# A change to a kernel

A Trainium2 kernel in raw Bass. Each change is traced through the code before it is run; then its result is given, and at the end why.

## The inputs

From the reference program:

~~~python
D_MODEL = 1024
BATCH = 1
SEQ = 256
DEPTH = 1
N_RET_HEADS = 8
RET_HEAD_DIM = D_MODEL // N_RET_HEADS
RET_WIDTH = N_RET_HEADS * RET_HEAD_DIM
RET_CHUNK = 128
ROPE_BASE = 10000.0
CONV_WIDTH = D_MODEL
CONV_GROUPS = 8
CONV_K = 3
FFN_HIDDEN = -(-8 * D_MODEL // (3 * 256)) * 256
EPS = 1e-6
N_MOD = 6
IN_SPLITS = [RET_WIDTH, RET_WIDTH, RET_WIDTH, RET_WIDTH,
             CONV_WIDTH, CONV_WIDTH, CONV_WIDTH,
             D_MODEL, D_MODEL]
IN_COLS = sum(IN_SPLITS)
DEPTH_2 = 2
CHUNK = 64
N_MIXERS = 2
N_RWKV = (DEPTH_2 + 1) // 2
N_MLSTM = DEPTH_2 // 2
NEG = -1e30
RW_HEAD = 64
RW_HEADS = D_MODEL // RW_HEAD
LORA_W = 64
LORA_A = 64
LORA_G = 160
RW_SEGS = (D_MODEL, LORA_W, D_MODEL, D_MODEL, LORA_A, LORA_G)
RW_IN = sum(RW_SEGS)
GN_EPS = 64e-5
ML_HEADS = 8
ML_QK = D_MODEL // 2 // ML_HEADS
ML_V = D_MODEL // ML_HEADS
ML_QKW = 2 * ML_HEADS * ML_QK
ML_VW = ML_HEADS * ML_V
ML_IN = ML_QKW + 2 * ML_VW + 2 * ML_HEADS
CONV_W = 4
GATE_CAP = 15.0
def setup_inputs(seed=0):
    out = dict(first_inputs(seed))
    for name, value in second_inputs(seed + 1).items():
        if name != "x":
            out[name + "_2"] = value
    return out
def setup_inputs(seed=0):
    import zlib
    import numpy as np
    out = dict(_drawn_inputs(seed))
    spreads = {}
    factors = {'ada_b': 3.178,
     'norm_mix_g': 8.0,
     'norm_ffn_g': 64.0,
     'final_norm_g': 2.8,
     'rw_w2_2': 8.0,
     'rw_a0_2': 8.0,
     'rw_k_k_2': 46.748,
     'rw_k_a_2': 23.237,
     'rw_gn_w_2': 31.853,
     'rw_gn_b_2': 64.0,
     'ml_conv_b_2': 8.0,
     'ml_b_i_2': 64.0,
     'ml_hn_w_2': 35.489,
     'ret_w_out': 4.312}
    for name, (base, spread) in spreads.items():
        noise = np.random.default_rng([zlib.crc32(name.encode()), seed]).standard_normal(out[name].shape)
        drawn = base * np.exp(spread * noise) if base else spread * noise
        out[name] = __import__('jax').numpy.asarray(drawn.astype(out[name].dtype))
    for name, factor in factors.items():
        out[name] = (out[name] * factor).astype(out[name].dtype)
    return out
~~~

## The kernel

This version passes the check below. Parts that the changes do not touch are left out, as marked.

~~~python
from contextlib import ExitStack
import concourse.bass as bass
import numpy as np
from concourse import mybir
F32 = mybir.dt.float32
F32R = mybir.dt.float32r
I32 = mybir.dt.int32
ALU = mybir.AluOpType
ACT = mybir.ActivationFunctionType
P = 128
D = 1024
T = 256
NF = D // P
PLANE = NF * T
FFN = 2816
NH = FFN // P
EPS = 1e-6
GN_EPS = 64e-5
KAPPA = float(np.exp(-0.5))
CH = 64
LEVELS = 5
CAP = 15.0
RING = 4
KT = 4
COLS = 512
SLOT = KT * COLS
NPLANES = 15
C_ID, C_ONE, C_BLK, C_MASK, C_LVL = 0, 128, 256, 384, 640
C_CAUS = C_LVL + 128 * (LEVELS + 1)
C_FREQ = C_CAUS + P
C_ZERO = C_FREQ + 2
NCONST = C_ZERO + 64
TWO_PI = (6.28125, 0.0019350051879882812, 3.019916050561733e-07)
VECS = [("c", 8), ("c_2", 8), ("ada_b", 48), ("ada_b_2", 96), ("norm_mix_g", 8), ("norm_ffn_g", 8),
# ... lines 35 to 37 left out
VOFF = {}
# ... lines 39 to 42 left out
NVEC = _n
# ... lines 44 to 69 left out
def build(nc, d):
    ctx = ExitStack()
    with ctx:
        def sb(name, shape, dt=F32):
            return ctx.enter_context(nc.sbuf_tensor(name, shape, dt))
        sems = {}
        def S(name):
            if name not in sems:
                sems[name] = ctx.enter_context(nc.semaphore(name))
            return sems[name]
# ... lines 80 to 82 left out
        X = sb("X", [P, NF, T])
# ... lines 84 to 87 left out
        nscale = sb("nscale", [P, NF])
# ... lines 89 to 95 left out
        for first, n in ((0, 1), (1, 1), (2, 1), (3, 1), (4, 1), (5, 1), (2, 3), (5, 3)):
            with ExitStack() as at_plane:
                if first:
                    at_plane.enter_context(nc.sbuf_tensor(f"below{first}_{n}", [P, first, PLANE], F32))
                parts_r[first, n] = at_plane.enter_context(nc.sbuf_tensor(f"parts{first}_{n}", [P, n, PLANE], F32R))
        arena = sb("arena", [P, NPLANES, PLANE])
        acc = [ctx.enter_context(nc.psum_tensor(f"acc{b}", [P, 1024], F32)) for b in range(2)]
        aux = [ctx.enter_context(nc.psum_tensor(f"aux{b}", [P, 512], F32)) for b in range(4)]
        def pl(i):
            return arena[:, i, :].rearrange("p (f t) -> p f t", t=T)
        def plr(i):
            return parts_r[i, 1][:, 0, :].rearrange("p (f t) -> p f t", t=T)
        def bcast(ap, n):
            return ap.rearrange("p (a t) -> p a t", a=1).to_broadcast([ap.shape[0], n, ap.shape[1]])
        def cc(o, n=P):
            return cst[:, o:o + n]
        def V(name, i=0, n=1, rows=P):
            return vec[0:rows, VOFF[name] + i:VOFF[name] + i + n]
# ... lines 114 to 116 left out
        def wait_filled(e, kind, name):
            a, n = (acc_jobs, 2) if kind == "acc" else (aux_jobs, 4)
            a = a[name]
            e.wait_ge(S(f"{kind}_filled{a % n}"), a // n + 1)
            return (acc if kind == "acc" else aux)[a % n]
        def drained(kind, name):
            a, n = (acc_jobs, 2) if kind == "acc" else (aux_jobs, 4)
            return S(f"{kind}_drained{a[name] % n}")
        def wait_drained(e, kind, name):
            a, n = (acc_jobs, 2) if kind == "acc" else (aux_jobs, 4)
            a = a[name]
            e.wait_ge(S(f"{kind}_drained{a % n}"), a // n + 1)
# ... lines 129 to 134 left out
        def add_slot(kind, dst, srcs):
            slots.append((kind, dst, srcs))
            return len(slots) - 1
        def landed(e, j):
            n = sum(len(slots[i][2]) for i in range(j % RING, j + 1, RING))
            e.wait_ge(S(f"w_landed{j % RING}"), 16 * n)
        def rows_of(w, k0, n, c0, ncols):
            return (P, 0, n, ncols, w[k0 * P:(k0 + n) * P, c0:c0 + ncols].rearrange("(k p) n -> p k n", p=P))
        def ada_half():
            g, half = len(ada_slots) // 2, len(ada_slots) % 2
            if g < 36:
                w = (d["ada_w"][0], d["ada_w_2"][0], d["ada_w_2"][1])[g // 12]
                ada_slots.append(add_slot("ada", None, [rows_of(w, KT * half, KT, (g % 12) * COLS, COLS)]))
        def ahead(name, n):
            j, n_split, n_ada = job_last[name], 0, 0
            while j + 1 < len(slots) and n_split < n:
                kind = slots[j + 1][0]
                if kind == "ada" and n_ada == 1:
                    break
                n_split += kind == "split"
                n_ada += kind == "ada"
                j += 1
            return j
        N_FIRST = 4
        def ada_sum(g):
            return arena[:, 10, COLS * g:COLS * (g + 1)] if g < N_FIRST else adaacc[:, :]
        A_IN, B_IN = (0, 1), (2, 3)
        HID_HI, HID_LO = 2, 5
        AR = arena[:, 4:6, :].rearrange("p a n -> p (a n)").rearrange("p (f g r t) -> p f g r t", f=NF, g=2, r=2)
        MM = arena[:, 11:15, :].rearrange("p a n -> p (a n)").rearrange("p (h q) -> p h q", q=512)
        TI = arena[:, 2, :].rearrange("p (h t) -> p h t", t=P)
        TT = arena[:, 3, :].rearrange("p (h t) -> p h t", t=P)
        NM = arena[:, 1, 0:1024].rearrange("p (b n) -> p b n", n=512)
        UU = arena[:, 1, 1024:2048].rearrange("p (b n) -> p b n", n=512)
        BTOK, KTOK = arena[:, 9, 0:1024], arena[:, 9, 1024:2048]
        XSA = arena[:, 2, 0:1024]
        SAT = arena[:, 2, 1024:2048]
# ... lines 172 to 183 left out
        def hid(base):
            return parts_r[base, 3][:, :, :].rearrange("p a n -> p (a n)")[:, 0:NH * T].rearrange(
                "p (f t) -> p f t", t=T)
        def tok(plane):
            return arena[:, plane, :].rearrange("p (g n) -> p g n", g=2)
        FW = [512] * 5 + [256]
        def level_steps(lv):
            steps = [("u", 0), ("u", 1), ("v", 0), ("u", 2), ("v", 1), ("t", 0), ("u", 3), ("v", 2), ("t", 1),
                     ("v", 3), ("t", 2), ("t", 3)]
            return [st for st in steps if lv < LEVELS or st[0] != "t"]
        @block.tensor
        def _(pe):
            n_used, n_hi_used, n_in, n_h = [0], [0], [0], [0]
            def begin(kind, name):
                jobs, n = (acc_jobs, 2) if kind == "acc" else (aux_jobs, 4)
                a = jobs[name] = len(jobs)
                if a >= n:
                    pe.wait_ge(S(f"{kind}_drained{a % n}"), a // n)
                return (acc if kind == "acc" else aux)[a % n], S(f"{kind}_filled{a % n}"), a // n + 1
            def mm(out, lhsT, rhs, start, stop):
                return pe.matmul(out, lhsT, rhs, start=start, stop=stop, skip_group_check=True)
            def ada_reduce(g):
                ps, filled, _ = begin("aux", f"ada{g}")
                pe.wait_ge(S("ada_summed"), g + 1)
                for m in range(4):
                    last = mm(ps[:, m:m + 1], ada_sum(g)[:, m * P:(m + 1) * P], ones[:, 0:1], m == 0, True)
                last.then_inc(filled, 1)
            def new_input(n=NF):
                base = n_in[0]
                n_in[0] += n
                return lambda k: pe.wait_ge(S("in_ready"), base + k + 1)
            def norm_input():
                base = n_h[0]
                n_h[0] += NF
                return (lambda k: pe.wait_ge(S("h_hi"), base + k + 1)), new_input()
# ... lines 219 to 232 left out
                def reduce_ready(before):
                    while 2 * len(streamed) + 1 < len(ada_slots) and ada_slots[2 * len(streamed) + 1] < before:
                        g = len(streamed)
                        streamed.append(g)
                        ada_reduce(g)
                        after_job[name].append(g)
# ... lines 239 to 242 left out
                        pe.wait_ge(S("w_hi"), q + 1)
                        w_h, w_l = whi[:, q % 2, :], wlo[:, q % 2, :]
                        if isinstance(ready, tuple):
                            parts = [(w_h, (x_hi,), ready[0]), (w_l, (x_hi,), None), (w_h, (x_lo,), ready[1])]
                        else:
                            parts = [(w_h, (x_hi, x_lo), ready), (w_l, (x_hi,), None)]
                    else:
                        landed(pe, j)
                        parts = [(ring[:, j % RING, :], (x_hi,), ready)]
                    for i, (wt, xs, wait) in enumerate(parts):
                        if i == 1:
                            if len(parts) == 2:
                                n_hi_used[0] += 1
                                last.then_inc(S("w_hi_used"), 1)
                                hi_used.append((S("w_hi_used"), n_hi_used[0]))
                            reduce_ready(j)
                            if before_end and k0 + n == nk:
                                before_end()
                            pe.wait_ge(S("w_split"), q + 1)
                        for i_m, (off, wd, m) in enumerate(tiles):
                            for k in range(n):
                                if wait and i_m == 0:
                                    wait(k0 + k)
                                rows = P if not srcs or k < len(srcs) - 1 else srcs[-1][0]
                                for x in xs:
                                    o = k * ncols + off
                                    last = mm(ps[0:wd, m * T:(m + 1) * T], wt[0:rows, o:o + wd],
                                              x[0:rows, k0 + k, :],
                                              k0 + k == 0 and i == 0 and x is xs[0] and m % 2 == 0,
                                              k0 + k == nk - 1 and i == len(parts) - 1)
                    if k0 + n < nk:
                        n_used[0] += 1
                        last.then_inc(S("w_used"), 1)
                        end = (S("w_used"), n_used[0])
                    else:
                        last.then_inc(filled, 1)
                        end = (filled, nth)
                    if x_lo is not None and len(parts) == 3:
                        hi_used.append(end)
                    if x_lo is not None:
                        used.append(end)
                    else:
                        freed[j] = end
                job_last[name] = max(j for _, _, j in todo)
                reduce_ready(job_last[name])
                if reuse is None:
                    ada_half()
                return todo[-1][2]
            def norm(i, fs=range(NF)):
                if fs[0] == 0:
                    norm_ps[0] = begin("aux", f"norm{i}")[0:2]
                ps, filled = norm_ps[0]
                for f in fs:
                    pe.wait_ge(S("sq_ready"), NF * i + f + 1)
                    last = mm(ps[:, 0:T], ones, pl(14)[:, f, :], f == 0, f == NF - 1)
                if fs[-1] == NF - 1:
                    last.then_inc(filled, 1)
            norm_ps = [None]
            first_half, second_half = range(NF // 2), range(NF // 2, NF)
            def sums(name, sem, lhsT, plane, j):
                ps, filled, _ = begin("aux", f"{name}{j}")
                pe.wait_ge(S(sem), j + 1)
                mm(ps[:, :], lhsT, arena[:, plane, 512 * j:512 * (j + 1)], True, True).then_inc(filled, 1)
            def to_tokens(name, plane, g, b, waits):
                ps, filled, _ = begin("aux", f"{name}{g}{b}")
                waits()
                for m in range(4):
                    last = pe.matmul(ps[:, m * P:(m + 1) * P], pl(plane)[:, 4 * b + m, g * P:(g + 1) * P], ident,
                                     is_transpose=True, start=m == 0, stop=True, skip_group_check=True)
                last.then_inc(filled, 1)
            def ffn(l, wg, cg, wu, cu, wd, next_norm):
                x = (plr(0), plr(1))
                r = norm_input()
                for c, n in enumerate(FW):
                    stream(f"fg{l}{c}", wg, cg + COLS * c, n, NF, *x, ready=r if c == 0 else None)
                    stream(f"fu{l}{c}", wu, cu + COLS * c, n, NF, *x)
                r = new_input(NH)
                for c in range(2):
                    stream(f"fd{l}{c}", wd, COLS * c, COLS, NH, hid(HID_HI), hid(HID_LO), ready=r if c == 0 else None,
                           before_end=(lambda: norm(next_norm, first_half)) if c == 1 else None)
                norm(next_norm, second_half)
            def pair(name, w, c0, planes, ready=None, next_norm=None):
                for c in range(2):
                    stream(f"{name}{c}", w, c0 + COLS * c, COLS, NF, plr(planes[0]), plr(planes[1]),
                           ready=ready if c == 0 else None,
                           before_end=(lambda: norm(next_norm, first_half)) if next_norm and c == 1 else None)
                if next_norm:
                    norm(next_norm, second_half)
            for half in range(2 * N_FIRST):
                ada_half()
            pe.wait_ge(S("cst_in"), 16)
            for g in range(N_FIRST):
                if g == N_FIRST - 1:
                    norm(0)
                streamed.append(g)
                ada_reduce(g)
            w_in = d["w_in"][0]
            pair("q", w_in, 0, A_IN, norm_input())
            pe.wait_ge(S("cst_in"), 32)
            pair("k", w_in, D, A_IN)
            pair("v", w_in, 2 * D, A_IN)
            pair("g", w_in, 3 * D, A_IN)
            for g in range(2):
                for b in range(2):
                    to_tokens("vt", 4, g, b, lambda: wait_drained(pe, "acc", f"v{b}"))
            pair("b", w_in, 4 * D, A_IN)
            def ret_scores(h):
                ps, filled, _ = begin("aux", f"rs{h}")
                pe.wait_ge(S("roped"), 2)
                mm(ps[:, 0:T], pl(3)[:, h, 0:P], pl(2)[:, h, :], True, True)
                mm(ps[:, T:T + P], pl(3)[:, h, P:T], pl(2)[:, h, P:T], False, True).then_inc(filled, 1)
            def weighted(name, h, w, vplane, sem, n, den):
                ps, filled, _ = begin("aux", f"{name}{h}")
                pe.wait_ge(S(sem), n)
                last = mm(ps[:, 0:T], tok(vplane)[:, 0, h * P:(h + 1) * P], w[:, 0:T], True, False)
                last = mm(ps[:, P:T], tok(vplane)[:, 1, h * P:(h + 1) * P], w[:, T:T + P], False, True)
                if den:
                    last = mm(ps[:, T:2 * T], ones, w[:, 0:T], False, False)
                    last = mm(ps[:, T + P:2 * T], ones, w[:, T:T + P], False, True)
                last.then_inc(filled, 1)
            def ret_y(h):
                if h == 0:
                    for g in range(2):
                        for b in range(2):
                            wait_drained(pe, "aux", f"vt{g}{b}")
                weighted("ry", h, pbuf[:, h % 2, :], 5, "ret_w", h + 1, False)
            ret_scores(0)
            ret_scores(1)
            for n, (c0, nm) in enumerate([(5, "c"), (6, "u")]):
                for c in range(2):
                    stream(f"{nm}{c}", w_in, c0 * D + COLS * c, COLS, NF, plr(0), plr(1))
                    h = 2 * (2 * n + c)
                    ret_y(h)
                    ret_y(h + 1)
                    if h + 2 < NF:
                        ret_scores(h + 2)
                        ret_scores(h + 3)
            stream("ga0", w_in, 7 * D, COLS, NF, plr(0), plr(1))
            for h in range(NF):
                wait_drained(pe, "aux", f"ry{h}")
            for j in range(4):
                sums("rmean", "ry_all", ones, 13, j)
            stream("ga1", w_in, 7 * D + COLS, COLS, NF, plr(0), plr(1))
            for j in range(4):
                sums("rvar", "ret_sq", ones, 14, j)
            pair("gb", w_in, 8 * D, A_IN)
            pair("co", d["conv_w_out"][0], 0, B_IN, new_input())
            pair("ro", d["ret_w_out"][0], 0, A_IN, new_input())
            pair("mo", d["mix_w_out"][0], 0, B_IN, new_input(), 1)
            ffn(0, d["ffn_w_gate"][0], 0, d["ffn_w_up"][0], 0, d["ffn_w_down"][0], 2)
            norm(3)
            w_in = d["rw_w_in_2"][0]
            def small(name, w, c0, ncols, x, ready, tiles):
                stream(name, w, c0, ncols, NF, x, None, ready=ready, tiles=tiles)
            small("wl", w_in, D, 64, pl(0), new_input(), [(0, 64, 0)])
            small("al", w_in, 3 * D + 64, 64, pl(1), new_input(), [(0, 64, 0)])
            four = lambda c: [(c * COLS + m * P, P, m) for m in range(4)]
            for nm, src, w, x in (("w2", "wl", d["rw_w2_2"][0], lora[:, 0:1, :]),
                                  ("a2", "al", d["rw_a2_2"][0], lora[:, 1:2, :]),
                                  ("g2", "gl", d["rw_g2_2"][0], lora[:, 2:4, :])):
                if nm == "g2":
                    pair("r", w_in, 0, (0, 1), new_input())
                    pair("kk", w_in, D + 64, (4, 5), new_input())
                    small("gl", w_in, 3 * D + 128, 160, pl(14), new_input(), [(0, P, 0), (P, 32, 1)])
                    for j in range(4):
                        sums("kkn", "kk_sq", blk, 3, j)
                wait_drained(pe, "acc", src)
                if nm == "g2":
                    srcs = [(P, 0, 1, D, w[0:P, :].rearrange("(k p) n -> p k n", k=1)),
                            (32, D, 1, D, w[P:P + 32, :].rearrange("(k p) n -> p k n", k=1))]
                    nk = 2
                else:
                    srcs = [(64, 0, 1, D, w.rearrange("(k p) n -> p k n", k=1))]
                    nk = 1
                j = stream(nm + "0", w, 0, D, nk, x, None, tiles=four(0), srcs=srcs)
                stream(nm + "1", w, 0, D, nk, x, None, tiles=four(1), srcs=srcs, reuse=j)
            for j in range(4):
                sums("bon", "rk_ready", blk, 11, j)
            pair("vv", w_in, 2 * D + 64, (0, 1), new_input())
            for g in range(2):
                for b in range(2):
                    to_tokens("wt", 11, g, b, lambda: wait_drained(pe, "acc", f"vv{b}"))
            rows = [slice(0, 64), slice(64, 128)]
            bh, kh = pl(7), pl(10)
            for g in range(2):
# ... lines 428 to 537 left out
            def ml_num(h):
                if h == 0:
                    for g in range(2):
                        for b in range(2):
                            wait_drained(pe, "aux", f"mt{g}{b}")
                weighted("nd", h, dbuf[:, 3 + h % 2, :], 6, "ml_w", h + 1, True)
# ... lines 544 to 561 left out
        def _(act):
            count = {}
            def do(ins, sig="act_step"):
                count[sig] = count.get(sig, 0) + 1
                last[0] = sig
                ins.then_inc(S(sig), 1)
            last = [None]
            def fence(sig=None):
                act.wait_ge(S(sig or last[0]), count[sig or last[0]])
            f_ = act.activation
            split_at = [0]
            def pump(upto):
                while split_at[0] < len(split_of) and split_of[split_at[0]] <= upto:
                    q = split_at[0]
                    j = split_of[q]
                    _, _, srcs = slots[j]
                    n = sum(s[2] * s[3] for s in srcs)
                    landed(act, j)
                    if q >= 2:
                        act.wait_ge(*hi_used[q - 2])
                        act.wait_ge(S("w_split"), q - 1)
                    f_(whi[:, q % 2, 0:n], ring[:, j % RING, 0:n], ACT.Copy).then_inc(S("w_hi"), 1)
                    split_at[0] += 1
            def job(name):
                pump(ahead(name, 2))
            def drain(kind, name, out, in_, func, last=True, **kw):
                ins = f_(out, in_, func, **kw)
                if last:
                    ins.then_inc(drained(kind, name), 1)
                else:
                    do(ins)
            def drain4(name, plane, c, func):
                job(name)
                ps = wait_filled(act, "acc", name)
                drain("acc", name, arena[:, plane, 1024 * c:1024 * (c + 1)], ps[:, :], func)
            def squares(i, fs):
                if fs[0] == NF // 2 or len(fs) == NF:
                    load_table(ACT.Sqrt)
                for f in fs:
                    if i:
                        act.wait_ge(S("x_ready"), NF * (i - 1) + f + 1)
                    do(f_(pl(14)[:, f, :], X[:, f, :], ACT.Square), "sq_ready")
            def last_pair(name, i):
                job(f"{name}0")
                squares(i, range(NF // 2))
                job(f"{name}1")
                squares(i, range(NF // 2, NF))
            def norm(i):
                ps = wait_filled(act, "aux", f"norm{i}")
                drain("aux", f"norm{i}", rs[:, :], ps[:, 0:T], ACT.Sqrt, scale=1.0 / D, bias=EPS)
            scaled = [0]
            def shift(l, which, val, planes, sig="h_hi"):
                for f in range(NF):
                    act.wait_ge(S("h_scaled"), NF * scaled[0] + f + 1)
                    out = plr(planes[0])[:, f, :] if planes else pl(val)[:, f, :]
                    do(f_(out, pl(val)[:, f, :], ACT.Identity,
                          bias=mods[:, l, 24 * which + f:24 * which + f + 1]), sig)
                scaled[0] += 1
            def load_table(func):
                do(f_(tiny[:, :], cst[:, C_ONE:C_ONE + 1], func))
            def head_inverse(name, plane, scale, eps):
                for j in range(4):
                    ps = wait_filled(act, "aux", f"{name}{j}")
                    drain("aux", f"{name}{j}", arena[:, plane, 512 * j:512 * (j + 1)], ps[:, :], ACT.Ln,
                          scale=scale, bias=eps)
                for j in range(4):
                    act.wait_ge(drained("aux", f"{name}{j}"), aux_jobs[f"{name}{j}"] // 4 + 1)
                    quarter = arena[:, plane, 512 * j:512 * (j + 1)]
                    do(f_(quarter, quarter, ACT.Exp, scale=-0.5), "head_inv")
            def ffn(l, i):
                for c, n in enumerate(FW):
                    job(f"fg{l}{c}")
                    ps = wait_filled(act, "acc", f"fg{l}{c}")
                    if c >= 2:
                        act.wait_ge(S("prod_ready"), len(FW) * l + c - 1)
                    drain("acc", f"fg{l}{c}", silug[:, c % 2, 0:n // P, :].rearrange("p m t -> p (m t)"),
                          ps[:, 0:2 * n], ACT.Silu)
                    job(f"fu{l}{c}")
                last_pair(f"fd{l}", i)
            act.dma_start(posi, d["positions"].partition_broadcast(P)).then_inc(S("pos_in"), 16)
# ... lines 642 to 658 left out
            def tokens(name, g, b, dst):
                ps = wait_filled(act, "aux", f"{name}{g}{b}")
                drain("aux", f"{name}{g}{b}", dst[:, 512 * b:512 * (b + 1)], ps[:, :], ACT.Copy)
            def ret_drain(h):
                ps = wait_filled(act, "aux", f"ry{h}")
                drain("aux", f"ry{h}", pl(13)[:, h, :], ps[:, 0:T], ACT.Copy)
            for n in range(4):
                if n < 2:
                    drain4(f"c{n}", 8, n, ACT.Copy)
                else:
                    job(f"u{n - 2}")
                ret_drain(2 * n)
                ret_drain(2 * n + 1)
# ... lines 672 to 677 left out
            head_inverse("rvar", 14, 1.0 / P, EPS)
            drain4("gb0", 10, 0, ACT.Sigmoid)
            drain4("gb1", 10, 1, ACT.Sigmoid)
            for nm in ("co", "ro"):
                for c in range(2):
                    job(f"{nm}{c}")
            last_pair("mo", 1)
            norm(1)
# ... lines 686 to 691 left out
            for nm, rws, b, func in (("wl", 64, 0, ACT.Tanh), ("al", 64, 1, ACT.Copy)):
                job(nm)
                ps = wait_filled(act, "acc", nm)
                drain("acc", nm, lora[0:rws, b, :], ps[0:rws, 0:T], func)
            for nm, bias, plane in (("w2", "rw_w0_2", 6), ("a2", "rw_a0_2", 7)):
                for c in range(2):
                    job(f"{nm}{c}")
                    ps = wait_filled(act, "acc", f"{nm}{c}")
                    for m in range(4):
# ... lines 701 to 705 left out
            for j in range(4):
                act.wait_ge(S("kk_raw"), 2 * j + 2)
                do(f_(arena[:, 3, 512 * j:512 * (j + 1)], arena[:, 2, 512 * j:512 * (j + 1)], ACT.Square), "kk_sq")
            job("gl")
            ps = wait_filled(act, "acc", "gl")
            do(f_(lora[:, 2, :], ps[:, 0:T], ACT.Sigmoid))
# ... lines 712 to 734 left out
            def turn(name, g, b):
                ps = wait_filled(act, "aux", name)
                drain("aux", name, TI[:, 4 * b:4 * b + 4, :].rearrange("p h t -> p (h t)"), ps[:, :], ACT.Copy)
# ... lines 738 to 775 left out
            for c in range(2):
                drain4(f"qk{c}", 2, c, ACT.Copy)
            job("gt")
            act.wait_ge(S("gate_b"), 1)
            ps = wait_filled(act, "acc", "gt")
# ... lines 781 to 832 left out
        def _(dve):
            count = {}
            def do(ins, sig="dve_step"):
                count[sig] = count.get(sig, 0) + 1
                last[0] = sig
                ins.then_inc(S(sig), 1)
                return count[sig]
            last = [None]
            def fence(sig=None):
                dve.wait_ge(S(sig or last[0]), count[sig or last[0]])
            tt, ts, stt = dve.tensor_tensor, dve.tensor_scalar, dve.scalar_tensor_tensor
            cp = dve.tensor_copy
            at = [0]
            n_split, n_ada = [0], [0]
            def pump(upto):
                while at[0] <= min(upto, len(slots) - 1):
                    j = at[0]
                    kind, _, srcs = slots[j]
                    if kind == "split":
                        q = n_split[0]
                        n = sum(s[2] * s[3] for s in srcs)
                        dve.wait_ge(S("w_hi"), q + 1)
                        if q >= 2:
                            dve.wait_ge(*used[q - 2])
                        tt(wlo[:, q % 2, 0:n], ring[:, j % RING, 0:n], whi[:, q % 2, 0:n].bitcast(F32),
                           ALU.subtract).then_inc(S("w_split"), 1)
                        freed[j] = (S("w_split"), q + 1)
                        n_split[0] += 1
                    elif kind == "ada":
                        g, half = n_ada[0] // 2, n_ada[0] % 2
                        cs = silu_c[:, (0 if g < 12 else 8) + KT * half:][:, 0:KT]
                        if g == 0 and half == 0:
                            dve.wait_ge(S("c_ready"), 1)
                        landed(dve, j)
                        if half == 0 and g > N_FIRST:
                            wait_filled(dve, "aux", f"ada{g - 1}")
                        for k in range(KT):
                            w = ring[:, j % RING, k * COLS:(k + 1) * COLS]
                            if half == 0 and k == 0:
                                last_ada[0] = (S("dve_step"), do(ts(ada_sum(g), w, cs[:, 0:1], None, ALU.mult)))
                                continue
                            dve.wait_ge(*last_ada[0])
                            sig = "dve_step" if k < KT - 1 else ("ada_half", "ada_summed")[half]
                            n = do(stt(out=ada_sum(g), in0=w, scalar=cs[:, k:k + 1], in1=ada_sum(g),
                                       op0=ALU.mult, op1=ALU.add), sig)
                            last_ada[0] = (S(sig), n)
                        freed[j] = last_ada[0]
                        n_ada[0] += 1
                    at[0] += 1
            last_ada = [None]
            def ada_finish(g):
                ps = wait_filled(dve, "aux", f"ada{g}")
                l, c = g // 12, 4 * (g % 12)
                b = V("ada_b", c, 4) if l == 0 else V("ada_b_2", 48 * (l - 1) + c, 4)
                tt(mods[:, l, c:c + 4], ps[:, 0:4], b, ALU.add).then_inc(drained("aux", f"ada{g}"), 1)
                ada_done[0] = g
            ada_done = [-1]
            def job(name):
                pump(ahead(name, 1))
            def done(name):
                for g in after_job[name]:
                    ada_finish(g)
                pump(ahead(name, 2))
            def mod(l, i, f=0, n=1):
                g = 12 * l + (8 * i + f + n - 1) // 4
                assert g <= ada_done[0], (l, i, g, ada_done[0])
                return mods[:, l, 8 * i + f:8 * i + f + n]
            def mods_ready(l, i):
                g = 12 * l + (8 * i + 7) // 4
                assert g <= ada_done[0]
                wait_drained(dve, "aux", f"ada{g}")
            def to_input(planes, val, f, nhid=None, sig="in_ready"):
                hi, lo = planes
                n = do(cp(hi, val))
                dve.wait_ge(S("dve_step"), n)
                do(tt(lo, val, hi.bitcast(F32), ALU.subtract), sig)
            def plane_input(planes, plane, fs=range(NF)):
                hi, lo, val = plr(planes[0]), plr(planes[1]), pl(plane)
                n = do(cp(hi[:, fs[0], :], val[:, fs[0], :]))
                for f in fs:
                    m = n
                    if f != fs[-1]:
                        n = do(cp(hi[:, f + 1, :], val[:, f + 1, :]))
                    dve.wait_ge(S("dve_step"), m)
                    do(tt(lo[:, f, :], val[:, f, :], hi[:, f, :].bitcast(F32), ALU.subtract), "in_ready")
                fence()
            def norm_scale(i):
                wait_drained(dve, "aux", f"norm{i}")
                do(dve.reciprocal(rs[:, :], rs[:, :]))
                fence()
            def norm_mod(i, l, which, gain, val, planes, sig="in_ready"):
                mods_ready(l, 3 * which + 1)
                sc, sh = mod(l, 3 * which + 1, 0, NF), 3 * which
                if gain:
                    do(stt(out=nscale[:, :], in0=sc, scalar=1.0, in1=V(gain, 0, NF), op0=ALU.add, op1=ALU.mult))
                else:
                    do(ts(nscale[:, :], sc, 1.0, None, ALU.add))
                norm_scale(i)
                for f in range(NF):
                    do(stt(out=pl(val)[:, f, :], in0=X[:, f, :], scalar=nscale[:, f:f + 1], in1=rs[:, :],
                           op0=ALU.mult, op1=ALU.mult), "h_scaled")
                if planes:
                    for f in range(NF):
                        dve.wait_ge(S("h_hi"), norm_mods[0] * NF + f + 1)
                        do(stt(out=plr(planes[1])[:, f, :], in0=pl(val)[:, f, :], scalar=mod(l, sh, f),
                               in1=plr(planes[0])[:, f, :].bitcast(F32), op0=ALU.add, op1=ALU.subtract), "in_ready")
                    norm_mods[0] += 1
                pump(later[0])
            norm_mods, later = [0], [-1]
            def head_center(name, plane, n, sig):
                for j in range(4):
                    ps = wait_filled(dve, "aux", f"{name}mean{j}")
                    y = arena[:, plane, 512 * j:512 * (j + 1)]
                    stt(out=y, in0=ps[:, :], scalar=-1.0 / n, in1=y, op0=ALU.mult, op1=ALU.add)\
                        .then_inc(drained("aux", f"{name}mean{j}"), 1)
            n_head_inv = [0]
            def head_inv_ready():
                n_head_inv[0] += 1
                dve.wait_ge(S("head_inv"), n_head_inv[0])
            def head_scale(plane, sqp):
                for j in range(4):
                    sl = slice(512 * j, 512 * (j + 1))
                    head_inv_ready()
                    do(tt(arena[:, plane, sl], arena[:, plane, sl], arena[:, sqp, sl], ALU.mult))
            def update_x(name, l, i):
                for c in range(2):
                    job(f"{name}{c}")
                    ps = wait_filled(dve, "acc", f"{name}{c}")
                    for m in range(4):
                        f = 4 * c + m
                        do(stt(out=X[:, f, :], in0=ps[:, m * T:(m + 1) * T], scalar=mod(l, i, f), in1=X[:, f, :],
                               op0=ALU.mult, op1=ALU.add), "x_ready")
                    dve_drained(f"{name}{c}")
                    if c == 0:
                        done(f"{name}{c}")
                for g in after_job[f"{name}1"]:
                    ada_finish(g)
                later[0] = ahead(f"{name}1", 2)
            def dve_drained(name):
                dve.wait_ge(S("x_ready"), count["x_ready"])
                dve.sem_inc(drained("acc", name), 1)
            def ffn(l, ml, mw):
                for c, n in enumerate(FW):
                    job(f"fg{l}{c}")
                    done(f"fg{l}{c}")
                    job(f"fu{l}{c}")
                    wait_drained(dve, "acc", f"fg{l}{c}")
                    ps = wait_filled(dve, "acc", f"fu{l}{c}")
                    pr = prod[:, c % 2, 0:n // P, :]
                    tt(pr.rearrange("p m t -> p (m t)"), ps[:, 0:2 * n],
                       silug[:, c % 2, 0:n // P, :].rearrange("p m t -> p (m t)"), ALU.mult)\
                        .then_inc(drained("acc", f"fu{l}{c}"), 1)
                    wait_drained(dve, "acc", f"fu{l}{c}")
                    o = slice(4 * c, 4 * c + n // P)
                    k = do(cp(hid(HID_HI)[:, o, :], pr), "prod_ready")
                    dve.wait_ge(S("prod_ready"), k)
                    for m in range(n // P):
                        do(tt(hid(HID_LO)[:, 4 * c + m, :], pr[:, m, :],
                              hid(HID_HI)[:, 4 * c + m, :].bitcast(F32), ALU.subtract), "in_ready")
                    done(f"fu{l}{c}")
                update_x(f"fd{l}", ml, mw)
            def skip(names):
                for n in names:
                    job(n)
                    done(n)
            pump(2 * N_FIRST - 3)
            for g in range(N_FIRST - 1):
                ada_finish(g)
            pump(2 * N_FIRST - 1)
            ada_finish(N_FIRST - 1)
            norm_mod(0, 0, 0, "norm_mix_g", 13, A_IN)
            pump(9)
            dve.wait_ge(S("pos_in"), 16)
            dve.wait_ge(S("cst_in"), 32)
            scr = pl(9)
            do(cp(scr[:, 0, :], posi))
            fence()
            do(ts(scr[:, 0, :], scr[:, 0, :], cc(C_FREQ, 1), None, ALU.mult))
            fence()
            for dst, quarter in ((sinb, 0.0), (cosb, 0.25)):
                n = scr[:, 1, :]
                do(ts(n, scr[:, 0, :], float(1 / (2 * np.pi)), quarter, ALU.mult, ALU.add))
                fence()
                do(ts(n, n, 12582912.0, None, ALU.add))
                fence()
                do(ts(n, n, 12582912.0, None, ALU.subtract))
                fence()
                src = scr[:, 0, :]
                for part in TWO_PI:
                    do(stt(out=dst, in0=n, scalar=-part, in1=src, op0=ALU.mult, op1=ALU.add))
                    fence()
                    src = dst
                if quarter:
                    do(ts(dst, dst, float(np.pi / 2), None, ALU.add))
                    fence()
                do(ts(dst, dst, 3.1415925, -3.1415925, ALU.min, ALU.max), "angles")
            dve.wait_ge(S("trig"), 2)
            do(ts(sinb, sinb, cc(C_FREQ + 1, 1), None, ALU.mult))
            fence()
            def rope(plane, nm):
                for c in range(2):
                    wait_drained(dve, "acc", f"{nm}{c}")
                t, tmp = pl(plane), pl(14)
                for a, b in ((slice(0, 64), slice(64, 128)), (slice(64, 128), slice(0, 64))):
                    do(tt(tmp[a, :, :], t[b, :, :], bcast(sinb[b, :], NF), ALU.mult))
                fence()
                do(tt(t, t, bcast(cosb, NF), ALU.mult))
                fence()
                do(tt(t, t, tmp, ALU.add), "roped")
                fence("roped")
            skip(["q0", "q1", "k0"])
            rope(2, "q")
            skip(["k1", "v0"])
            rope(3, "k")
            skip(["v1", "g0", "g1"])
            for g in range(2):
                for b in range(2):
                    ps = wait_filled(dve, "aux", f"vt{g}{b}")
                    cp(tok(5)[:, g, 512 * b:512 * (b + 1)], ps[:, :]).then_inc(drained("aux", f"vt{g}{b}"), 1)
            skip(["b0", "b1"])
            def ret_weights(h):
                ps = wait_filled(dve, "aux", f"rs{h}")
                if h >= 2:
                    wait_filled(dve, "aux", f"ry{h - 2}")
                tt(pbuf[:, h % 2, :], ps[:, 0:384], dec[:, h, :], ALU.mult).then_inc(drained("aux", f"rs{h}"), 1)
                wait_drained(dve, "aux", f"rs{h}")
                dve.sem_inc(S("ret_w"), 1)
            dve.wait_ge(S("dec_in"), 16)
            ret_weights(0)
            ret_weights(1)
            for n in range(4):
                nm = f"c{n}" if n < 2 else f"u{n - 2}"
                job(nm)
                if n >= 2:
                    c = n - 2
                    ps = wait_filled(dve, "acc", nm)
                    wait_drained(dve, "acc", f"c{c}")
                    o = arena[:, 8, 1024 * c:1024 * (c + 1)]
                    tt(o, ps[:, :], o, ALU.mult).then_inc(drained("acc", nm), 1)
                done(nm)
                if n < 3:
                    ret_weights(2 * n + 2)
                    ret_weights(2 * n + 3)
            job("ga0")
            done("ga0")
            for h in range(NF):
                wait_drained(dve, "aux", f"ry{h}")
            dve.sem_inc(S("ry_all"), 4)
            head_center("r", 13, P, "ret_c")
            for j in range(4):
                wait_drained(dve, "aux", f"rmean{j}")
                dve.sem_inc(S("ret_c"), 1)
            job("ga1")
            done("ga1")
            for c in range(2):
                wait_drained(dve, "acc", f"u{c}")
                wait_drained(dve, "acc", f"b{c}")
            u, cv = pl(8), pl(5)
            for f in range(NF):
                do(ts(cv[:, f, :], u[:, f, :], V("conv_w", 16 + f), None, ALU.mult))
                fence()
                for tap, back in ((1, 1), (0, 2)):
                    do(stt(out=cv[:, f, back:T], in0=u[:, f, 0:T - back], scalar=V("conv_w", 8 * tap + f),
                           in1=cv[:, f, back:T], op0=ALU.mult, op1=ALU.add))
                    fence()
                do(tt(pl(7)[:, f, :], pl(7)[:, f, :], cv[:, f, :], ALU.mult))
                fence()
                to_input((plr(2)[:, f, :], plr(3)[:, f, :]), pl(7)[:, f, :], f)
            job("gb0")
            done("gb0")
            head_scale(13, 14)
            fence()
            do(tt(arena[:, 6, :], arena[:, 6, :], arena[:, 13, :], ALU.mult))
            fence()
            job("gb1")
            done("gb1")
            wait_filled(dve, "acc", "gb1")
            plane_input(A_IN, 6)
            for c in range(2):
                job(f"co{c}")
                wait_drained(dve, "acc", f"gb{c}")
                ps = wait_filled(dve, "acc", f"co{c}")
                tt(arena[:, 8, 1024 * c:1024 * (c + 1)], ps[:, :], arena[:, 10, 1024 * c:1024 * (c + 1)], ALU.mult)\
                    .then_inc(drained("acc", f"co{c}"), 1)
                done(f"co{c}")
            for c in range(2):
                job(f"ro{c}")
                ps = wait_filled(dve, "acc", f"ro{c}")
                o = arena[:, 9, 1024 * c:1024 * (c + 1)]
                tt(o, ps[:, :], o, ALU.mult).then_inc(drained("acc", f"ro{c}"), 1)
                wait_drained(dve, "acc", f"ro{c}")
                wait_drained(dve, "acc", f"co{c}")
                do(tt(o, o, arena[:, 8, 1024 * c:1024 * (c + 1)], ALU.add))
                fence()
                plane_input(B_IN, 9, range(4 * c, 4 * c + 4))
                done(f"ro{c}")
            update_x("mo", 0, 2)
            norm_mod(1, 0, 1, "norm_ffn_g", 13, A_IN)
            ffn(0, 0, 5)
            norm_scale(2)
            for f in range(NF):
                do(stt(out=X[:, f, :], in0=X[:, f, :], scalar=V("final_norm_g", f), in1=rs[:, :], op0=ALU.mult,
                       op1=ALU.mult), "x_ready")
            norm_mod(3, 1, 0, None, 2, None)
            dve.wait_ge(S("h_whole"), NF)
            hf, xx = pl(2), pl(3)
            do(tt(xx[:, :, 1:T], hf[:, :, 0:T - 1], hf[:, :, 1:T], ALU.subtract))
            do(ts(xx[:, :, 0:1], hf[:, :, 0:1], -1.0, None, ALU.mult))
            fence()
            def mixed(i, plane, sig="in_ready"):
                for f in range(NF):
                    do(stt(out=pl(plane)[:, f, :], in0=xx[:, f, :], scalar=V("rw_mix_2", 8 * i + f), in1=hf[:, f, :],
                           op0=ALU.mult, op1=ALU.add), sig)
            mixed(1, 0)
            mixed(4, 1)
            mixed(0, 13, "dve_step")
            fence()
            skip(["wl", "al"])
            wait_filled(dve, "acc", "al")
            plane_input((0, 1), 13)
            mixed(2, 13, "dve_step")
            fence()
            skip(["w20", "w21"])
            plane_input((4, 5), 13)
            mixed(5, 14)
            mixed(3, 13, "dve_step")
            skip(["a20", "a21"])
            for c in range(2):
                wait_drained(dve, "acc", f"w2{c}")
            ld, cum = pl(6), pl(12)
            for f in range(NF):
                for n in range(4):
                    sl = slice(64 * n, 64 * n + 64)
                    do(dve.tensor_tensor_scan(cum[:, f, sl], ld[:, f, sl], cst[:, C_ZERO:C_ZERO + 64], 0.0,
                                              ALU.add, ALU.add))
                if f == 3:
                    skip(["r0"])
            skip(["r1"])
            wait_filled(dve, "acc", "r1")
            plane_input((0, 1), 13)
            dve.sem_inc(S("cum_ready"), 1)
            skip(["kk0", "kk1"])
            for c in range(2):
                wait_drained(dve, "acc", f"kk{c}")
                wait_drained(dve, "acc", f"a2{c}")
                wait_drained(dve, "acc", f"r{c}")
            for f in range(NF):
                do(ts(pl(2)[:, f, :], pl(10)[:, f, :], V("rw_k_k_2", f), None, ALU.mult), "kk_raw")
            job("gl")
            for f in range(NF):
                do(ts(pl(11)[:, f, :], pl(7)[:, f, :], 1.0, V("rw_k_a_2", f), ALU.subtract, ALU.mult))
            fence()
            do(stt(out=arena[:, 10, :], in0=arena[:, 11, :], scalar=1.0, in1=arena[:, 10, :], op0=ALU.add,
                   op1=ALU.mult))
            fence()
            for f in range(NF):
                do(stt(out=pl(11)[:, f, :], in0=pl(9)[:, f, :], scalar=V("rw_r_k_2", f), in1=pl(10)[:, f, :],
                       op0=ALU.mult, op1=ALU.mult))
            fence()
            dve.sem_inc(S("rk_ready"), 4)
            done("gl")
            for j in range(4):
                ps = wait_filled(dve, "aux", f"kkn{j}")
# ... lines 1196 to 1201 left out
            for g in range(2):
                gs = slice(g * P, (g + 1) * P)
                do(tt(AR[:, :, g, 1, :], pl(9)[:, :, gs], pl(14)[:, :, gs], ALU.mult), "hats")
            job("g20")
            dve.wait_ge(S("decays"), 2)
            do(tt(arena[:, 10, :], arena[:, 10, :], arena[:, 13, :], ALU.mult), "hats")
            do(tt(arena[:, 7, :], arena[:, 7, :], arena[:, 13, :], ALU.mult))
            done("g20")
            for j in range(4):
                sl = slice(512 * j, 512 * (j + 1))
# ... lines 1212 to 1217 left out
            do(stt(out=arena[:, 7, :], in0=arena[:, 7, :], scalar=-1.0, in1=arena[:, 2, :], op0=ALU.mult,
                   op1=ALU.mult), "hats")
            job("vv0")
            for g in range(2):
                a_hat = AR[:, :, g, 0, :]
                kkn, em = pl(2)[:, :, g * P:(g + 1) * P], pl(14)[:, :, g * P:(g + 1) * P]
                do(cp(a_hat[:, :, 0::64], kkn[:, :, 0::64]), "hats")
                for c in range(2):
                    do(tt(a_hat[:, :, 64 * c + 1:64 * c + 64], kkn[:, :, 64 * c + 1:64 * c + 64],
                          em[:, :, 64 * c:64 * c + 63], ALU.mult), "hats" if c else "dve_step")
            done("vv0")
            skip(["vv1"])
            for c in range(2):
# ... lines 1231 to 1318 left out
            G = lambda i: gts[:, i, :]
# ... lines 1320 to 1386 left out
            ffn(2, 2, 5)
            norm_scale(7)
            for f in range(NF):
                do(stt(out=pl(0)[:, f, :], in0=X[:, f, :], scalar=V("final_w_2", f), in1=rs[:, :], op0=ALU.mult,
                       op1=ALU.mult), "y_out")
        @block.sync
        def _(sp):
            sp.dma_start(vec[:, :], d["vec"]).then_inc(S("vec_in"), 16)
            for j, (kind, _, srcs) in enumerate(slots):
                if j == 1:
                    sp.dma_start(cst[:, 0:C_BLK], d["cst"][:, 0:C_BLK]).then_inc(S("cst_in"), 16)
                if j == 2 * N_FIRST - 4:
                    sp.dma_start(X[:, :, :], d["x"]).then_inc(S("x_in"), 16)
                if j == 2 * N_FIRST + 3:
                    sp.dma_start(cst[:, C_BLK:], d["cst"][:, C_BLK:]).then_inc(S("cst_in"), 16)
                if j >= RING:
# ... lines 1403 to 1410 left out
_VEC_NAMES = [n for n, _ in VECS]
_BIG = ["positions", "ada_w", "w_in", "ret_w_out", "conv_w_out", "mix_w_out", "ffn_w_gate", "ffn_w_up", "ffn_w_down",
        "ada_w_2", "rw_w_in_2", "rw_w2_2", "rw_a2_2", "rw_g2_2", "rw_w_out_2", "ml_w_in_2", "ml_b_i_2", "ml_b_f_2",
        "ml_w_out_2", "ffn_w_gu_2", "ffn_w_down_2"]
def kernel(**inputs):
# ... lines 1416 to 1424 left out
    for n, a in arrays.items():
        d[n] = nc.dram_tensor(f"in_{n}", a.shape, mybir.dt.from_np(a.dtype), kind="ExternalInput").ap()
    d["out"] = nc.dram_tensor("out_y", (P, NF, T), F32, kind="ExternalOutput").ap()
# ... lines 1428 to 1432 left out
~~~

## The check

Each version is built for the chip and then run in the instruction-level simulator with its race detector on. The run must end, and the outputs must be finite and agree with the reference within bounds. A version can fail by a data race, a semaphore race, a deadlock, NaN or inf, wrong values, a read of memory that it has not written, or a refusal by the build. The simulator fills memory that was never written with NaN and refuses most reads of bytes that still belong to an earlier tile.

## Change 1, to the kernel above

~~~diff
--- before.py
+++ after.py
@@ -332,7 +332,7 @@
                 ada_half()
             pe.wait_ge(S("cst_in"), 16)
             for g in range(N_FIRST):
-                if g == N_FIRST - 1:
+                if g == N_FIRST - 2:
                     norm(0)
                 streamed.append(g)
                 ada_reduce(g)
@@ -927,7 +927,9 @@
                     do(stt(out=nscale[:, :], in0=sc, scalar=1.0, in1=V(gain, 0, NF), op0=ALU.add, op1=ALU.mult))
                 else:
                     do(ts(nscale[:, :], sc, 1.0, None, ALU.add))
-                norm_scale(i)
+                fence()
+                if i > 0:
+                    norm_scale(i)
                 for f in range(NF):
                     do(stt(out=pl(val)[:, f, :], in0=X[:, f, :], scalar=nscale[:, f:f + 1], in1=rs[:, :],
                            op0=ALU.mult, op1=ALU.mult), "h_scaled")
@@ -996,10 +998,12 @@
                     job(n)
                     done(n)
             pump(2 * N_FIRST - 3)
-            for g in range(N_FIRST - 1):
+            for g in range(N_FIRST - 2):
                 ada_finish(g)
+            norm_scale(0)
             pump(2 * N_FIRST - 1)
-            ada_finish(N_FIRST - 1)
+            for g in range(N_FIRST - 2, N_FIRST):
+                ada_finish(g)
             norm_mod(0, 0, 0, "norm_mix_g", 13, A_IN)
             pump(9)
             dve.wait_ge(S("pos_in"), 16)
@@ -1098,8 +1102,10 @@
                 do(tt(pl(7)[:, f, :], pl(7)[:, f, :], cv[:, f, :], ALU.mult))
                 fence()
                 to_input((plr(2)[:, f, :], plr(3)[:, f, :]), pl(7)[:, f, :], f)
-            job("gb0")
-            done("gb0")
+                if f == 2:
+                    job("gb0")
+                if f == 4:
+                    done("gb0")
             head_scale(13, 14)
             fence()
             do(tt(arena[:, 6, :], arena[:, 6, :], arena[:, 13, :], ALU.mult))
~~~

### Trace

1. The diff, hunk by hunk.
- PE prologue: `norm(0)` moves from before `ada_reduce(3)` to before `ada_reduce(2)`. This touches aux banks 2 and 3, `aux_filled` and `aux_drained`.
- `norm_mod`: a `fence()` follows the write of `nscale`, and `norm_scale(i)` runs only for i > 0. This touches `nscale`, `rs` and `dve_step`.
- DVE prologue: `ada_finish(0)`, `ada_finish(1)`, `norm_scale(0)`, `pump(7)`, `ada_finish(2)`, `ada_finish(3)`, then `norm_mod(0, ...)`.
- Conv loop: `job("gb0")` runs after f == 2 and `done("gb0")` after f == 4, where both formerly followed f == 7. This touches `ring`, `wlo`, `adaacc`, `mods` and `w_split`.

2. Aux numbering. `begin` sets `a = jobs[name] = len(jobs)`. The old order was ada0=0, ada1=1, ada2=2, norm0=3, ada3=4. The new order is ada0=0, ada1=1, norm0=2, ada2=3, ada3=4. So norm0 is in bank 2, ada2 in bank 3, and ada3 reuses bank 0 after `pe.wait_ge(aux_drained0, 1)`. That increment comes from `ada_finish(0)`, which still runs before the DVE's first wait on norm0. ACT and DVE look numbers up by name, so norm0 means `aux_filled2 >= 1` and `aux_drained2 >= 1`, and ada2 the same on bank 3. Job 6 waits `aux_drained2 >= 1`, now met by ACT's Sqrt drain. Job 7 waits `aux_drained3 >= 1`, met by `ada_finish(2)`. Each bank has one outstanding drain, so no other increment can meet these waits.

3. Could the prologue form a cycle? `pump(5)` on DVE sums slots 0 to 5, which are g = 0, 1, 2; `ada_summed` reaches 3. PE reduces g 0 and 1, then norm(0) waits `sq_ready` 1 to 8. DVE finishes 0 and 1, then `norm_scale(0)` waits for norm0's drain. That drain needs X: sync issues X at `j == 2 * N_FIRST - 4`, i.e. j = 4, ahead of the `if j >= RING` branch. Slots 4 and 5 need only slots 0 and 1 freed. Nothing here needs g = 3.

4. What if ACT, in the omitted lines, converts weights before its `norm(0)`? Slots 8 and 9 are q0's splits, slot 10 is an ada slot, and q1's splits are 11 and 12. ACT's third split (q = 2) waits `hi_used[0]`, a PE use that needs the first norm's output, so only slots 8 and 9 could come earlier in a program that ran. They reuse the ring slots of 4 and 5, both freed by `pump(5)`, before the new stall. Slots 10 and 11 need 6 and 7 freed, but nothing before norm0's drain can need them. Closed.

5. After `norm_scale(0)`: `pump(7)` sums g = 3 and raises `ada_summed` to 4. PE, past norm(0), does ada2 (waits 3) and ada3 (waits 4). `pump` waits on a filled reduction only if `g > N_FIRST`; here g = 3, so it does not. `ada_finish(2)` and `ada_finish(3)` then find filled banks 3 and 0. `ada_done` goes 0, 1, 2, 3; `mods_ready(0, 1)` computes (8+7)//4 = 3 and its assertion holds.

6. Does `nscale` read stale `mods`? Columns 8 to 15 come from ada2 and ada3. `mods_ready` waits only ada3's drain, `aux_drained0 >= 2`, while ada2's add signals `aux_drained3`, and the two adds are now adjacent. The Trainium skill's Vector page warns that a same-engine read after write is stale without a semaphore or an intervening op. Here ada3's add follows ada2's on the same queue, and its completion is waited for. The PSUM page gives the VectorE queue as strict FIFO. The remaining question is whether completion of ada3's add carries ada2's in the detector. The unchanged program needs that relation: its `ada_finish(2)` was followed, up to the `nscale` write, by waits on later DVE instructions' semaphores and by none on its own increment, and `shift` reads ada1's columns after waiting only `h_scaled`. The relation is therefore in force here too.

7. `nscale` and `rs`. For i = 0 the new `fence()` directly follows `do(stt(out=nscale...))`, whose signal is `dve_step`, so the wait counts that write. `rs` was written by ACT's Sqrt, waited through `wait_drained`, inverted in place, and fenced inside `norm_scale(0)`. Between there and `norm_mod` only ada sums (plane 10) and `mods` are written. The next writer of `rs` is ACT's `norm(1)`, long after. X is covered through norm0's drain, which follows the squares. For i > 0 the extra fence adds only a wait on an issued DVE instruction. The direct calls `norm_scale(2)` and `norm_scale(7)` are unchanged.

8. The conv loop. After f = 0, 1, 2 the DVE enters `job("gb0")`: the pending ada slot, plus gb1's first split. That split waits `w_hi` from ACT and `used[q - 2]`, PE's end on gb0's first slot. Does either need conv outputs f = 3 to 7? PE's order is ga1, `rvar` sums, gb0, gb1, then `co` with `new_input()`. Only `co` waits the conv's `in_ready`. gb0 reads planes 0 and 1, ready since norm 0, and its splits were issued by `done("ga1")` (ahead by two).

9. ACT for that split: `drain4("gb0", ...)` calls `job`, pumping gb1's splits, after `head_inverse("rvar", ...)`. The latter waits on rvar sums, which wait `ret_sq`; the mean centring and four `ret_c` increments are before the conv loop. Lines 672 to 677 of ACT are omitted, so an extra wait there is not visible; the printed dataflow gives it no conv product to consume.

10. `done("gb0")` after f = 4 waits for any ada reduction listed under gb0. `reduce_ready(j)` sends it inside stream gb0; its sum was pumped earlier, and the reused banks are drained by ACT's rvar Ln passes or earlier DVE finishes. Then the pump splits gb1's second slot after PE's `(filled, nth)` of gb0. The order of ga1, gb0 and gb1 on the DVE's weight queue is unchanged.

11. Memory in the loop. The pump writes `wlo` and `adaacc`; conv uses planes 8, 5, 7 and parts 2, 3. ACT may drain gb0 into plane 10 meanwhile, which conv does not touch. Although the pump can change `last[0]`, f = 3 and f = 5 begin with a `do` that sets it back to `dve_step` before a fence. The pump's and `done`'s loop variables are function-local, so f is intact. After the loop `head_scale(13, 14)` waits `head_inv` for each quarter and is fenced before plane 6 is multiplied.

12. Weighing. No new operand, allocation or semaphore appears. The riskiest new access is the read of `mods` columns 8 to 11 just after adjacent adds, closed by `wait_drained(dve, "aux", f"ada{g}")` on the later add in a FIFO queue. The riskiest new wait is gb1's split inside the conv loop, closed by PE needing conv data only at `pair("co", ...)`. The forecast is that the version should pass, with small doubt for the omitted ACT lines.

Verdict before the run: it passes the check (chance of passing: 89 in 100).

### Result

The version passed the check.

## Why change 1 passed

A near version failed with a data race:

~~~text
RaceCondition: Single-core race (core 0)
READ(nscale) without proper synchronization with prior op WRITE(nscale) which is DVE instruction #38, but this READ is only synchronized with DVE instructions through #37.
Prior Instruction I-13105 : DVE TensorScalarPtr wait:S[aux_drained0]>=2 out=[dt.float32@nscale_set:[[8, 128], [1, 8]]] in=[dt.float32@mods_set+8:[[144, 128], [1, 8]], 1, dt.float32@vec_set+160:[[368, 128], [1, 8]]] op0=AluOpType.add reverse0=False op1=AluOpType.mult reverse1=False apply_transpose=False is_tensor_scalar_addr=False is_scalar_tensor_tensor=True is_tensor_tensor_scan=False negate_second_output=False  update:S[dve_step]++1
[cut]
~~~

From that version to this one:

~~~diff
--- before.py
+++ after.py
@@ -928,4 +928,5 @@
                 else:
                     do(ts(nscale[:, :], sc, 1.0, None, ALU.add))
+                fence()
                 if i > 0:
                     norm_scale(i)
@@ -1102,6 +1103,8 @@
                 fence()
                 to_input((plr(2)[:, f, :], plr(3)[:, f, :]), pl(7)[:, f, :], f)
-            job("gb0")
-            done("gb0")
+                if f == 2:
+                    job("gb0")
+                if f == 4:
+                    done("gb0")
             head_scale(13, 14)
             fence()
~~~

The likeliest break is `nscale`. `norm_mod(0, ...)` writes it with `do(stt(out=nscale[:, :], ...))`, and the loop at once reads `scalar=nscale[:, f:f + 1]` on the same engine.

In the kernel before the change, `norm_scale(i)` stood between them. Its closing `fence()` waited for a `dve_step` count that included the `nscale` write. Change 1 makes that call `if i > 0`, so i = 0 loses that wait. The added `fence()` replaces it: `dve_step` is the last signal, so the wait covers the write.

The near version differs here only by lacking that `fence()`. Its message names the pair: the write is DVE instruction #38, waiting `S[aux_drained0]>=2`, and the read is ordered only through #37.

The message applies the rule: issue order on the Vector queue does not order a read after a write. The Trainium skill's Vector engine page agrees: with no semaphore between two consecutive ops, a `[P,1]` statistic used as the next op's per-partition scalar was read stale on trn2.

The earlier `norm_scale(0)` also holds. It waits for norm0's drain, which on the printed lines needs X, the first constants and the sums of slots 0 to 3, and nothing of slots 6 and 7; its own `fence()` completes `rs`.

The trace in hindsight. The forecast was right. Step 7 decided it: the new `fence()` directly follows the `dve_step` write of `nscale`, and `rs` is fenced inside `norm_scale(0)`.

The recount agrees: ada3 is aux job 4 in bank 0, so its drain is `aux_drained0 >= 2`, the same wait the message prints.

Step 12 ranked the `mods` read as riskiest; the near run shows that the `nscale` read at i = 0 rests on the added `fence()`. The message's "through #37" fits step 6's relation that a later DVE completion carries earlier ones.

The pass settles the doubts in steps 4 and 9, which rested partly on omitted ACT lines. How a chip behaves is not run.

To carry over. When a call between a DVE write and a DVE read of the same bytes is moved or made conditional, check whether its closing wait also covered that write. If it did, each path that skips the call needs a wait or an explicit drain that covers the write before the read.
